# A change to a kernel

A Trainium2 kernel in Tile. Each change is traced through the code before it is run; then its result is given, and at the end why.

## The inputs

From the reference program:

~~~python
D_MODEL = 1024
BATCH = 1
SEQ = 1024
DEPTH = 1
HEAD_DIM = 64
BLK = 128
A_GROUPS = ((128, 1), (512, 4), (2048, 16))
A_HEADS = 4
B_Q_HEADS = 8
B_KV_HEADS = 2
B_WINDOW = 128
C_HEADS = 4
N_BRANCH = 3
NUM_BUCKETS = 32
MAX_DISTANCE = max(w for w, _ in A_GROUPS)
D_FF = 4 * D_MODEL
CONV_WIDTH = 3
EPS = 1e-6
A_WIDTH = A_HEADS * HEAD_DIM
B_WIDTH = B_Q_HEADS * HEAD_DIM
C_WIDTH = C_HEADS * HEAD_DIM
B_GROUP = B_Q_HEADS // B_KV_HEADS
N_A_GROUP_HEADS = len(A_GROUPS) * A_HEADS
N_BIAS_HEADS = N_A_GROUP_HEADS + B_Q_HEADS
A_QKV_COLS = 3 * N_A_GROUP_HEADS * HEAD_DIM
B_Q_COLS = B_WIDTH
B_KV_COLS = 2 * B_KV_HEADS * HEAD_DIM
C_QKV_COLS = 3 * C_WIDTH
GATE_COLS = N_BRANCH * D_MODEL
OFF_B_Q = A_QKV_COLS
OFF_B_KV = OFF_B_Q + B_Q_COLS
OFF_C = OFF_B_KV + B_KV_COLS
OFF_GATE = OFF_C + C_QKV_COLS
IN_COLS = OFF_GATE + GATE_COLS
SCALE = HEAD_DIM ** -0.5
kernel_name = 'hybrid_dilated_swa_stickbreak_convffn'
_drawn_inputs = setup_inputs
def setup_inputs(seed: int = 0) -> dict:
    key = jax.random.key(seed)
    ks = jax.random.split(key, 17)
    def nrm(k, shape, scale):
        return jax.random.normal(k, shape, jnp.float32) * scale
    def gain(k):
        return 1.0 + nrm(k, (DEPTH, D_MODEL), 0.1)
    return {
        'x': nrm(ks[0], (BATCH, SEQ, D_MODEL), 1.0),
        'rel_bias': nrm(ks[1], (NUM_BUCKETS, N_BIAS_HEADS), 0.5),
        'attn_pre_norm': gain(ks[2]),
        'w_in': nrm(ks[3], (DEPTH, D_MODEL, IN_COLS), D_MODEL ** -0.5),
        'b_gate': nrm(ks[4], (DEPTH, N_BRANCH, D_MODEL), 0.1),
        'sinks': nrm(ks[5], (DEPTH, B_Q_HEADS), 0.5),
        'w_br_a': nrm(ks[6], (DEPTH, A_WIDTH, D_MODEL), A_WIDTH ** -0.5),
        'w_br_b': nrm(ks[7], (DEPTH, B_WIDTH, D_MODEL), B_WIDTH ** -0.5),
        'w_br_c': nrm(ks[8], (DEPTH, C_WIDTH, D_MODEL), C_WIDTH ** -0.5),
        'w_out': nrm(ks[9], (DEPTH, D_MODEL, D_MODEL), D_MODEL ** -0.5),
        'attn_post_norm': gain(ks[10]),
        'ffn_pre_norm': gain(ks[11]),
        'w_up': nrm(ks[12], (DEPTH, D_MODEL, 2 * D_FF), D_MODEL ** -0.5),
        'conv_w': nrm(ks[13], (DEPTH, CONV_WIDTH, 2 * D_FF), CONV_WIDTH ** -0.5),
        'conv_b': nrm(ks[14], (DEPTH, 2 * D_FF), 0.02),
        'w_down': nrm(ks[15], (DEPTH, D_FF, D_MODEL), D_FF ** -0.5),
        'ffn_post_norm': gain(ks[16]),
    }
def setup_inputs(seed=0):
    import zlib
    import numpy as np
    out = dict(_drawn_inputs(seed))
    spreads = {}
    factors = {'sinks': 8.0, 'conv_b': 3.48}
    for name, (base, spread) in spreads.items():
        noise = np.random.default_rng([zlib.crc32(name.encode()), seed]).standard_normal(out[name].shape)
        drawn = base * np.exp(spread * noise) if base else spread * noise
        out[name] = __import__('jax').numpy.asarray(drawn.astype(out[name].dtype))
    for name, factor in factors.items():
        out[name] = (out[name] * factor).astype(out[name].dtype)
    return out
~~~

## The kernel

This version passes the check below. Parts that the changes do not touch are left out, as marked.

~~~python
import math
from contextlib import ExitStack
import numpy as np
import concourse.bass as bass
import concourse.tile as tile
from concourse import mybir
from concourse._compat import with_exitstack
F32 = mybir.dt.float32
F32R = mybir.dt.float32r
BF16 = mybir.dt.bfloat16
AF = mybir.ActivationFunctionType
ALU = mybir.AluOpType
PSUM = bass.MemoryType.PSUM
DRAM = bass.MemoryType.DRAM
P = 128
T = 1024
D = 1024
KT = D // P
DFF = 4096
NB = T // P
EPS = 1e-6
SCALE = 0.125
NEG = -3.0e38
A_DIL = (1, 4, 16)
OFF_AQ, OFF_AK, OFF_AV = 0, 768, 1536
OFF_BQ, OFF_BK, OFF_BV = 2304, 2816, 2944
OFF_CQ, OFF_CK, OFF_CV = 3072, 3328, 3584
OFF_G = 3840
NBUCKET = 32
MAX_DISTANCE = 2048
C_NEG, C_L, C_NL, C_ID, C_SEL = 0, 128, 256, 384, 512
N_Q, N_K = 12, 9
C_COLS = 512 + 3 * 128
def t5_bucket(dist):
    half = NBUCKET // 2
    nf = np.maximum(dist, 1).astype(np.float32)
    big = half + (
        np.log(nf / np.float32(half)) / np.float32(math.log(MAX_DISTANCE / half)) * np.float32(half)
    ).astype(np.int32)
    return np.where(dist < half, dist, np.minimum(big, NBUCKET - 1))
# ... lines 41 to 61 left out
def decoder_kernel(ctx, tc, x, rel_bias, attn_pre, w_in, b_gate, sinks, w_br_a, w_br_b, w_br_c,
# ... lines 63 to 68 left out
    const = ctx.enter_context(tc.tile_pool(name="const", bufs=1))
    mb = ExitStack()
    mbuf = mb.enter_context(tc.tile_pool(name="mbuf", bufs=1))
    scratch = ctx.enter_context(tc.tile_pool(name="scratch", bufs=1, space=DRAM))
    wa = ctx.enter_context(tc.tile_pool(name="wa", bufs=2, side="right"))
    psd = ctx.enter_context(tc.tile_pool(name="psd", bufs=3, space=PSUM))
    nc.scalar.preload_act_table_set("natural_log_exp_and_others")
    ident = const.tile([P, P], F32, name="ident")
    grow = const.tile([KT, P], F32, name="grow")
    nc.scalar.dma_start(grow, attn_pre.rearrange("o (c p) -> (o c) p", p=P))
    nc.scalar.dma_start(ident, consts[:, C_ID : C_ID + P])
    half = const.tile([P, 8], F32, name="half")
    nc.vector.memset(half, -0.5)
    q_d = scratch.tile([N_Q, 2, P, T], F32, name="q_d")
    k_d = scratch.tile([N_K, 4, P, T], F32, name="k_d")
    v_d = scratch.tile([9, P, NB, P], F32, name="v_d")
    gate_d = scratch.tile([3 * KT, P, T], F32, name="gate_d")
    x1_d = scratch.tile([T, D], F32, name="x1_d")
    g_d = scratch.tile([DFF, T], F32, name="g_d")
    def dram_bc(v):
        return bass.AP(v.tensor, v.offset, [[0, P], [1, v.shape[-1]]])
    def rstd_of(pool, ss, tag):
        ms = pool.tile([P, 1], F32, tag=tag + "m", name="ms", bufs=4)
        nc.vector.tensor_scalar(ms, ss, 1.0 / D, EPS, op0=ALU.mult, op1=ALU.add)
        rs = pool.tile([P, 1], F32, tag=tag + "r", name="rs", bufs=4)
        nc.gpsimd.tensor_tensor(rs, ms, half[:, 0:1], op=ALU.pow)
        return rs
    def split(hi, lo, src, scale=1.0):
        nc.scalar.activation(hi, src, AF.Copy, scale=scale)
        if isinstance(scale, float) and scale == 1.0:
            nc.vector.tensor_tensor(lo, src, hi.bitcast(F32), op=ALU.subtract)
        else:
            nc.vector.scalar_tensor_tensor(lo, src, scale, hi.bitcast(F32), op0=ALU.mult, op1=ALU.subtract)
    def sub(o, a, b):
        nc.vector.tensor_tensor(o, a, b, op=ALU.subtract)
    def add(o, a, b):
        nc.vector.tensor_tensor(o, a, b, op=ALU.add)
    ordered = False
    def pe(ins):
        return tc.keep_in_program_order(ins) if ordered else ins
    PASSES = ((0, 0), (0, 1), (1, 0))
    def mm3_steps(ps, st, mv, nk, start=True, stop=True, **kw):
        n = 0
        for k in range(nk):
            for a, b in PASSES:
                pe(nc.tensor.matmul(ps, st(a, k), mv(b, k), start=start and n == 0, stop=stop and n == 3 * nk - 1, **kw))
                n += 1
            yield
    def mm3(*args, **kw):
        for _ in mm3_steps(*args, **kw):
            pass
    def tok(n):
        return slice(512 * n, 512 * n + 512)
    def load_cols(pool, w, c):
        t = pool.tile([P, KT, P], F32, tag="raw", name="w_raw")
        nc.sync.dma_start(t, w[:, c * P : c * P + P].rearrange("(k p) c -> p k c", p=P))
        return t[:, 0:4], t[:, 4:8]
    def put(got, name, src, pool, bufs):
        t = pool.tile([P, 2, 4, P], F32R, tag="hl", name="w_hl", bufs=bufs)
        split(t[:, 0], t[:, 1], src)
        got[name] = lambda part, k: t[:, part, k, :]
    def weights_first(halves):
        a11, a12 = halves
        got = {"A": (a11, a12)}
        put(got, "P1", a11, wa, 4)
        put(got, "P2", a12, wa, 4)
        return got
    def weights_rest(S, w, c, got, begin):
        a11, a12 = got["A"]
        a21, a22 = load_cols(S.ws, w, c)
        s1 = S.ws.tile([P, 4, P], F32, tag="s1", name="s1", bufs=1)
        s2 = S.ws.tile([P, 4, P], F32, tag="s2", name="s2", bufs=1)
# ... lines 141 to 162 left out
    CH = dict(start=False, skip_group_check=True)
    class Strassen:
        def __init__(self, w, pairs, bank_b, bank_d):
            self.w, self.pairs, self.bank_b, self.bank_d = w, pairs, bank_b, bank_d
            self.bank_c, self.reload = bank_b, True
            self.B, self.raw, self.got, self.begun = {}, {}, [], []
        def mv(self, name):
            t = self.B[name]
            return lambda part, k: t[:, part, k, :]
        def load(self, f, pool=wa):
            self.raw[f] = load_cols(pool, self.w, self.pairs[f][0])
        def weights(self):
            f = len(self.got)
            if f not in self.raw:
                self.load(f)
            self.got.append(weights_first(self.raw[f]))
        def rest_steps(self, f):
            return weights_rest(self, self.w, self.pairs[f][1], self.got[f], f == 0)
        def rest(self, f):
            for _ in self.rest_steps(f):
                pass
        def first_steps(self, f):
            W = self.got[f]
            a = psd.tile([P, 512], F32, tag="d", name="st_a")
            b = self.bank_b("st_b")
            self.begun.append((a, b))
            yield from mm3_steps(a, W["P1"], self.mv("11"), 4)
            yield from mm3_steps(b, W["P2"], self.mv("21"), 4)
        def first(self):
            for _ in self.first_steps(len(self.begun)):
                pass
# ... lines 194 to 224 left out
        def run(self, ubuf, last=None, early=None):
            n = len(self.pairs)
            for f in range(n):
                if len(self.begun) <= f:
                    self.first()
                    if f == n - 3 and early:
                        early()
                    if f == n - 1 and last:
                        last()
                if f + 1 < n:
                    self.rest(f + 1)
                if f + 2 < len(self.got) and self.reload:
                    self.got[f + 2]["A"] = load_cols(wa, self.w, self.pairs[f + 2][0])
                elif len(self.got) <= f + 2 < n:
# ... lines 239 to 242 left out
    def operand(S, hbuf, name, t4="WP"):
        pool, tag = {"T2": (mbuf, "HA"), "T1": (hbuf, "HB"), "T3": (hbuf, "HC"),
                     "T4": (mbuf, t4), "22": (mbuf, "M1")}[name]
        S.B[name] = pool.tile([P, 2, 4, 512], F32R, tag=tag, name="b" + name)
# ... lines 247 to 249 left out
        def put_b(name, src):
            split(S.B[name][:, 0, ks, cols], S.B[name][:, 1, ks, cols], src)
        def t1(eng=nc.gpsimd):
            eng.tensor_tensor(f11, f12, f11, op=ALU.subtract)
            put_b("T1", f11)
        def t23(eng=nc.gpsimd):
            eng.tensor_tensor(f12, f22, f12, op=ALU.subtract)
            put_b("22", f22)
            sub(f11, f22, f11)
            put_b("T2", f11)
            put_b("T3", f12)
        def t4(eng=nc.vector):
            eng.tensor_tensor(f21, f21, f11, op=ALU.subtract)
            put_b("T4", f21)
        return t1, t23, t4
    p1a = ExitStack()
    hbuf = p1a.enter_context(tc.tile_pool(name="hbuf", bufs=1))
    b0x = ExitStack()
    b0 = b0x.enter_context(tc.tile_pool(name="b0", bufs=1, side="right"))
    psx = ExitStack()
    psz = psx.enter_context(tc.tile_pool(name="psz", bufs=2, space=PSUM))
    psb = ExitStack()
    pse = psb.enter_context(tc.tile_pool(name="pse", bufs=3, space=PSUM))
    wbx = ExitStack()
    wb = wbx.enter_context(tc.tile_pool(name="wb", bufs=2))
    ws = wbx.enter_context(tc.tile_pool(name="ws", bufs=2))
    def bank_d(name):
        return psd.tile([P, 512], F32, tag="d", name=name)
    def bank_z(name):
        return psz.tile([P, 512], F32, tag="z", name=name)
    QA, KA, VA = OFF_AQ // P, OFF_AK // P, OFF_AV // P
    QB, KB, VB = OFF_BQ // P, OFF_BK // P, OFF_BV // P
    QC, KC, VC, GT = OFF_CQ // P, OFF_CK // P, OFF_CV // P, OFF_G // P
# ... lines 283 to 286 left out
    proj = Strassen(w_in, pairs, lambda name: pse.tile([P, 512], F32, tag="e", name=name), bank_z)
    proj.wb, proj.ws = wb, ws
    proj.bank_c, proj.reload = bank_z, False
    xts = [mbuf.tile([P, 4, D], F32, tag="HA" if n == 0 else "WP", name=f"x{n}") for n in range(2)]
    xts = [xts[tt // 4][:, tt % 4, :] for tt in range(NB)]
# ... lines 292 to 296 left out
    junk = hbuf.tile([P, 2, D], F32, tag="HB", name="junk")
    g_attn = const.tile([P, KT], F32, name="g_attn")
    ps = bank_z("ps_g0")
    pe(nc.tensor.transpose(ps[:, :KT], grow, ident[:KT, :KT]))
    nc.vector.tensor_copy(g_attn, ps[:, :KT])
    proj.B["11"] = b0.tile([P, 2, 4, 512], F32R, name="b11")
    proj.B["21"] = b0.tile([P, 2, 4, 512], F32R, name="b21")
    hfs = [mbuf.tile([P, KT, 512], F32, tag=t, name=f"hf{n}") for n, t in enumerate(("HD", "M0"))]
    def rms(tt):
        ss = wb.tile([P, 1], F32, tag="ss", name="ss", bufs=8)
        nc.scalar.activation(junk[:, tt % 2], xts[tt], AF.Square, accum_out=ss)
        rs = rstd_of(wb, ss, "a")
        nc.vector.tensor_scalar(xts[tt], xts[tt], rs, None, op0=ALU.mult)
    def to_channels(grp, k):
        ps = bank_z("ps_xT")
        for i in range(4):
            pe(nc.tensor.transpose(ps[:, i * P : i * P + P], xts[4 * grp + i][:, k * P : k * P + P], ident))
        return ps
    def copy_channels(grp, k):
        nc.scalar.activation(hfs[grp][:, k, :], to_channels(grp, k), AF.Copy, scale=g_attn[:, k : k + 1])
    def first_operand(k, direct):
        hi, lo = (proj.B["11" if k < 4 else "21"][:, part, k % 4] for part in range(2))
        hf = hfs[0][:, k, :]
        if direct:
            split(hi, lo, to_channels(0, k), g_attn[:, k : k + 1])
            nc.gpsimd.tensor_tensor(hf, hi.bitcast(F32), lo.bitcast(F32), op=ALU.add)
        else:
            copy_channels(0, k)
            split(hi, lo, hf)
# ... lines 326 to 331 left out
    def open_operands(*names):
        for name in names:
            if name not in proj.B:
                operand(proj, hbuf, name)
# ... lines 336 to 366 left out
    mixbuf = mbuf.tile([P, 2, 2, T], F32, tag="M0", name="mixbuf")
    rv_d = scratch.tile([20, 384], F32, name="rv_d")
    rep_d = scratch.tile([20, P, 384], F32, name="rep_d")
    pvec = const.tile([P, 3, P], F32, name="pvec")
    sinks_row = const.tile([P, 8], F32, name="sinks_row")
    def init_vectors():
        nc.sync.dma_start(sinks_row, dram_bc(sinks))
        buf = mbuf.tile([P, 4096], F32, tag="HD", name="ibuf")
# ... lines 375 to 385 left out
        for i in range(3):
            n = 24 if i == 0 else P
            ps = bank_z("ps_vec")
            pe(nc.tensor.transpose(ps[:, :n], vrow[:n, i, :], ident[:n, :n]))
            nc.vector.tensor_copy(pvec[:, i, :n], ps[:, :n])
        nc.vector.memset(table[NBUCKET : NBUCKET + 1, :], 1.0)
        for s in range(4):
            h0, nh = 4 * s, (4 if s < 3 else 8)
            ps = bank_z("ps_rv")
            pe(nc.tensor.matmul(ps[:nh, :384], table[:, h0 : h0 + nh], oh[:, s, :], start=True, stop=True))
            rv = buf[:nh, 2560 + 384 * s : 2560 + 384 * s + 384]
            nc.vector.tensor_copy(rv, ps[:nh, :384])
            nc.gpsimd.dma_start(rv_d[h0 : h0 + nh, :], rv)
        nc.gpsimd.dma_start(rep_d, bass.AP(rv_d.tensor, rv_d.offset, [[384, 20], [0, P], [1, 384]]))
# ... lines 400 to 402 left out
    HR = (slice(0, 64), slice(64, 128))
    def dil_of(c):
        for o in (QA, KA, VA):
            if o <= c < o + 6:
                return A_DIL[(c - o) // 2]
        return 1
    def by_residue(t, dil):
        return t.rearrange("p (l r) -> p r l", r=dil)
    QK = [c for pr in pairs for c in pr if c < GT and not (VA <= c < VA + 6 or c == VB or c >= VC)]
    QS = [c for c in QK if c < KA or QB <= c < KB or QC <= c < KC]
    KS = [c for c in QK if c not in QS]
    VS = [c for pr in pairs for c in pr if VA <= c < VA + 6 or c == VB or VC <= c < GT]
# ... lines 415 to 419 left out
        def res(t):
            return t if dil == 1 else t.rearrange("p (r l) -> p r l", r=dil)
# ... lines 422 to 440 left out
    def keep_v(c, u, r):
# ... lines 442 to 447 left out
        for n in range(2):
            ps = bank_z("ps_v")
            for i in range(4):
                b = 4 * n + i
                r, l = divmod(b * P, T // dil)
                t0 = dil * l + r
                pe(nc.tensor.transpose(ps[:, i * P : i * P + P], u[:, t0 : t0 + dil * (P - 1) + 1 : dil], ident))
            nc.vector.tensor_copy(v[:, 4 * n : 4 * n + 4, :], ps.rearrange("p (i c) -> p i c", i=4))
        nc.gpsimd.dma_start(v_d[VS.index(c)], v)
    def keep(f, us):
# ... lines 458 to 460 left out
        if f in (0, 14):
            hst["b"] = mbuf.tile([P, 2, 2, T], F32, tag="HD", name="hst")
# ... lines 463 to 476 left out
    def bias_pair(pool, tag, h0, own_only):
        w = P if own_only else 2 * P
        b = pool.tile([P, 2, 2 * P], F32, tag=tag, name="bias")
        off = rep_d.offset + h0 * P * 384 + (255 if own_only else 127)
        nc.sync.dma_start(b[:, :, :w], bass.AP(rep_d.tensor, off, [[383, P], [P * 384, 2], [1, w]]))
        if own_only:
            nc.vector.memset(b[64:128, :, 0:64], NEG)
        return b
    def load_q(dst, c, cols=slice(0, T), eng=nc.sync, which=None):
        which = slice(0, 2) if which is None else slice(which, which + 1)
        eng.dma_start(dst.bitcast(F32), q_d[QS.index(c), which, :, cols].rearrange("h p t -> p h t"))
    def load_k(dst, c, which, cols=slice(0, T), eng=nc.sync):
        eng.dma_start(dst.bitcast(F32), k_d[KS.index(c), which, :, cols].rearrange("h p t -> p h t"))
    def unit_tiles(odd):
        if odd:
            t = mbuf.tile([P, 4, T], F32R, tag="HA", name="qk")
            q, k, kl = t[:, 0:2], t[:, 2:4], ub.tile([P, 2, T], F32R, tag="kl", name="kl")
        else:
            q = ua.tile([P, 2, T], F32R, tag="q", name="q")
            k4 = ua.tile([P, 4, T], F32R, tag="k", name="k")
            k, kl = k4[:, 0:2], k4[:, 2:4]
        return dict(q=q, k=k, kl=kl)
    def per_head(t):
        return [t[:, hh] for hh in range(2)]
    def load_A(n):
        p, g = divmod(n, 3)
        g = A_ORDER[g]
        u = units_A[n] = unit_tiles(n % 2)
        u["bias"] = bias_pair(ub if n % 2 else ua, "bias", 4 * g + 2 * p, g == 2)
        load_q(u["q"], QA + 2 * g + p)
        load_k(u["k"], KA + 2 * g + p, slice(0, 2))
        load_k(u["kl"], KA + 2 * g + p, slice(2, 4))
        u.update({x: per_head(u[x]) for x in ("q", "k", "kl")})
    def load_A_values(n):
        p, g = divmod(n, 3)
        v = units_A[n]["v"] = (ub if n % 2 else ua).tile([P, NB, P], F32, tag="v", name="v")
        nc.sync.dma_start(v, v_d[VS.index(VA + 2 * A_ORDER[g] + p)])
    A_ORDER = (1, 2, 0)
    units_A, uB, uC = {}, {}, {}
    def load_B_qk(p, cols=slice(0, T)):
        if p == 0:
            t = mbuf.tile([P, 4, T], F32R, tag="HD", name="b_qk")
            uB.update(qk=t, q=per_head(t), k=[t[:, 2], t[:, 2]], kl=[t[:, 3], t[:, 3]])
        load_q(uB["qk"][:, 0:2, cols], QB + p, cols, nc.sync)
        if p % 2 == 0:
            load_k(uB["qk"][:, 2:4, cols], KB, slice(p // 2, 4, 2), cols, nc.sync)
    def bias_B(p):
        return bias_pair(ub if p % 2 else ua, "biasB", 12 + 2 * p, False)
    def load_C(p, n, t):
        for hh in range(2):
            load_q(t["q"][hh].unsqueeze(1), QC + p, tok(n), which=hh)
            for i, x in enumerate(("k", "kl")):
                load_k(t[x][hh].unsqueeze(1), KC + p, slice(2 * i + hh, 2 * i + hh + 1), tok(n))
        nc.sync.dma_start(t["v"], v_d[VS.index(VC + p), :, 4 * n : 4 * n + 4])
        return t
    def first_C():
        u = unit_tiles(0)
        u["v"] = ua.tile([P, NB, P], F32, tag="v", name="v")
        for n in range(2):
            load_q(u["q"][:, :, tok(n)], QC, tok(n))
            for i, x in enumerate(("k", "kl")):
                load_k(u[x][:, :, tok(n)], KC, slice(2 * i, 2 * i + 2), tok(n))
            nc.sync.dma_start(u["v"][:, 4 * n : 4 * n + 4], v_d[VS.index(VC), :, 4 * n : 4 * n + 4])
            half = {x: [u[x][:, hh, tok(n)] for hh in range(2)] for x in ("q", "k", "kl")}
            uC.setdefault(0, []).append(dict(v=u["v"][:, 4 * n : 4 * n + 4], **half))
    proj.post = keep
    first_bias = []
    def last():
        nonlocal ua
        b0x.close()
        ua = pr1.enter_context(tc.tile_pool(name="ua", bufs=1, side="right"))
        load_A(0)
        load_A_values(0)
        first_bias.append(bias_B(0))
    def early():
        load_B_qk(0)
# ... lines 553 to 560 left out
    pso = ps1.enter_context(tc.tile_pool(name="pso", bufs=1, space=PSUM))
    ub = ph1.enter_context(tc.tile_pool(name="ub", bufs=1))
    uB["v"] = wa.tile([P, NB, P], F32, tag="raw", name="b_v")
    nc.sync.dma_start(uB["v"], v_d[VS.index(VB)])
    ap = ph1.enter_context(tc.tile_pool(name="att", bufs=2))
    sm = ph1.enter_context(tc.tile_pool(name="small", bufs=2))
    stage = [ap.tile([P, 512], F32, tag="x", name="stage", bufs=8) for _ in range(2)]
    nc.gpsimd.dma_start(stage[0], consts[:, :512])
    nc.gpsimd.dma_start(stage[1][:64, : 3 * P], consts[:64, C_SEL : C_SEL + 3 * P])
    tri = sm.tile([P, 2, P], F32R, name="tri", bufs=1)
    negd = sm.tile([P, 2, P], F32R, name="negd", bufs=1)
    sel = sm.tile([64, 3, P], F32R, name="sel", bufs=1)
# ... lines 573 to 577 left out
    nsink = sm.tile([P, 8, 2], F32, name="nsink", bufs=1)
    psink = sm.tile([P, 8, 2], F32, name="psink", bufs=1)
# ... lines 580 to 582 left out
    wT = sm.tile([64, 512], F32R, name="wT", bufs=1)
# ... lines 584 to 586 left out
    def open_o(br, tag, half=0):
        t = mbuf.tile([P, 2, 2, T], F32R, tag=tag, name="o_hl")
        for k in range(2):
            for n in range(2):
                o_hl[br, 2 * half + k, n] = [t[:, k, part, tok(n)] for part in range(2)]
    def put_o(br, k, n, src):
        split(*o_hl[br, k, n], src)
    def mm_qk(z, q, k, kl, ss, ms):
        pe(nc.tensor.matmul(z, q[:, ss], k[:, ms], start=True, stop=False))
        pe(nc.tensor.matmul(z, q[:, ss], kl[:, ms], start=False, stop=True))
    def att_C():
        steps = [(p, c, j) for p in range(2) for c in range(4) for j in range(2 * c + 1, -1, -1)]
        banks = {}
        def two(t):
            return t.rearrange("p (h t) -> p h t", h=2)
        def logits(n):
            p, c, j = steps[n]
            c0 = P if j == 2 * c + 1 else 0
            z = two(bank_d("z_c"))
            for hh in range(2):
                for m, x in enumerate(("k", "kl")):
                    pe(nc.tensor.matmul(z[:, hh, c0:], uC[p][j // 4][x][hh][:, j % 4 * P : j % 4 * P + P],
                                     uC[p][c // 2]["q"][hh][:, 256 * (c % 2) + c0 : 256 * (c % 2) + 256],
                                     start=m == 0, stop=m == 1 and j < 2 * c))
                if j >= 2 * c:
                    pe(nc.tensor.matmul(z[:, hh, c0 : c0 + P], negd[:, 0, :], negd[:, 1, :], start=False, stop=True))
            ab = two(ap.tile([P, 512], F32, tag="pT", name="ab", bufs=4))[:, :, c0:]
            sp = [two(t)[:, :, c0:] for t in uC["sp"][n % len(uC["sp"])]]
            z, zs = z[:, :, c0:], two(uC["zs"][n % len(uC["zs"])])[:, :, c0:]
            nc.vector.tensor_copy(zs, z)
            z = zs
            if n % 2 == 0:
                nc.scalar.activation(ab, z, AF.Abs)
                nc.scalar.activation(ab, ab, AF.Exp, scale=-1.0)
            else:
                nc.vector.scalar_tensor_tensor(ab, z, -1.0, z, op0=ALU.mult, op1=ALU.min)
                nc.scalar.activation(ab, ab, AF.Exp)
            nc.scalar.activation(ab, ab, AF.Ln, bias=1.0)
            nc.vector.scalar_tensor_tensor(ab, z, 0.0, ab, op0=ALU.max, op1=ALU.add)
            nc.scalar.activation(sp[0], ab, AF.Copy)
            nc.gpsimd.tensor_tensor(sp[1], ab, sp[0].bitcast(F32), op=ALU.subtract)
            return p, c, j, c0, z, sp
        def weights(n, p, c, j, c0, z, sp):
            if j == 2 * c + 1:
                banks["cum"] = two(pso.tile([P, 512], F32, tag="cum", name="cum"))
            cum, w = banks["cum"][:, :, c0:], z
            for m, part in enumerate(sp):
                pe(nc.tensor.matmul(cum, Lm, part, start=m == 0 and j == 2 * c + 1, stop=True, skip_group_check=True))
            sub(w, z, cum)
            nc.scalar.activation(w, w, AF.Exp)
            return w
        def carry(n, p, c, j, c0, z, sp):
            if j > 0:
                for part in sp:
                    pe(nc.tensor.matmul(banks["cum"][:, :, c0:], NLm, part, start=False, stop=True, skip_group_check=True))
        def values(n, p, c, j, c0, z, sp, w):
            if j == 2 * c + 1:
                banks["o"] = pso.tile([P, 512], F32, tag="o", name="o_c")
            o = banks["o"]
            for hh in range(2):
                pe(nc.tensor.matmul(o[HR[hh], c0:256], uC[p][j // 4]["v"][:, j % 4, HR[hh]], w[:, hh], start=(j == 2 * c + 1), stop=(j == 0),
                                 skip_group_check=True))
            if j == 0:
                if c % 2 == 0:
                    o_c.append((p, c // 2, ap.tile([P, 512], F32, tag="x", name="oc", bufs=8)))
                nc.scalar.copy(o_c[-1][2][:, 256 * (c % 2) : 256 * (c % 2) + 256], o[:, :256])
        live, ws_ = [], []
        for n in range(3):
            live.append(logits(n))
            yield
        for n in range(len(steps)):
            if n > 0:
                carry(n - 1, *live[n - 1])
            ws_.append(weights(n, *live[n]))
            yield
            if n > 0:
                values(n - 1, *live[n - 1], ws_[n - 1])
            if n + 3 < len(steps):
                live.append(logits(n + 3))
            if steps[n] == (0, 3, 2):
                load_C(1, 1, uC[1][1])
            yield
        values(n, *live[n], ws_[n])
    o_c = []
    def att_AB(u, vcol, bias, banded, own, negm, soften, done, otag):
        live, bank = {}, {}
        def scores(n):
            i0 = 2 * n
            ws = [P if own(i) else 2 * P for i in (i0, i0 + 1)]
            ss = []
            for hh in range(2):
                z = psd.tile([P, 2, 2 * P], F32, tag="d", name="z_ab")
                for b in range(2):
                    i, w = i0 + b, ws[b]
                    mm_qk(z[:, b, :w], u["q"][hh], u["k"][hh], u["kl"][hh],
                          slice(i * P, i * P + P), slice((i + 1) * P - w, (i + 1) * P))
                s = ap.tile([P, 2, 2 * P], F32, tag="s", name="s_ab", bufs=3)
                for b in range(2):
                    w = ws[b]
                    boff = 2 * P - w if banded else 0
                    nc.vector.tensor_tensor_reduce(
                        out=s[:, b, :w], in0=z[:, b, :w], in1=bias[:, hh, boff : boff + w], scale=-1.0,
                        scalar=3.0e38, op0=ALU.add, op1=ALU.min, accum_out=negm(hh, i0 + b))
                ss.append(s)
            prs = [ap.tile([P, 2, 2 * P], F32, tag="e", name="pr", bufs=8) for _ in range(2)]
            live[n] = ws, prs, soften(i0, ss, prs, ws)
        def settled(n):
            ws, prs, rest = live[n]
            if rest:
                rest()
        def transposed(n):
            ws, prs, _ = live[n]
            pTs = []
            slots = [(b, c) for b in range(2) for c in range(ws[b] // P)]
            for hh in range(2):
                ps = psz.tile([P, 4, P], F32, tag="z", name="ps_pT")
                for m, (b, c) in enumerate(slots):
                    pe(nc.tensor.transpose(ps[:, m, :], prs[hh][:, b, c * P : c * P + P], ident))
                pT = ap.tile([P, 4, P], F32, tag="pT", name="pT", bufs=4)
                nc.vector.tensor_copy(pT[:, : len(slots), :], ps[:, : len(slots), :])
                pTs.append(pT)
            live[n] = ws, slots, pTs
        def values(n):
            ws, slots, pTs = live.pop(n)
            if n % 2 == 0:
                bank["o"] = pso.tile([P, 512], F32, tag=otag, name="o_ab")
            o = bank["o"]
            for m, (b, c) in enumerate(slots):
                i, nch = 2 * n + b, ws[b] // P
                for hh in range(2):
                    pe(nc.tensor.matmul(o[HR[hh], (i % 4) * P : (i % 4) * P + P],
                                     u["v"][:, i - (nch - 1) + c, vcol(hh) : vcol(hh) + 64], pTs[hh][:, m, :],
                                     start=(c == 0), stop=(c == nch - 1)))
            if n % 2 == 1:
                done(n // 2, o)
        return scores, settled, transposed, values
    a_state = {0: ({}, {}), 1: ({}, {})}
    def att_A(p, g, u):
# ... lines 725 to 727 left out
        st = sm.tile([P, NB, 2, 2], F32, tag="st", name="st", bufs=4)
        def soften(i0, ss, prs, ws):
            for hh in range(2):
                for b, w in enumerate(ws):
                    nc.scalar.activation(prs[hh][:, b, :w], ss[hh][:, b, :w], AF.Exp, scale=-1.0,
                                         bias=st[:, i0 + b, hh, 0:1], accum_out=st[:, i0 + b, hh, 1:2])
        def done(n, o):
            if n == 0:
                num.extend(ap.tile([P, 512], F32, tag="x", name="num", bufs=8) for _ in range(2))
            if g == 0:
                nc.scalar.copy(num[n], o)
                return
            nr, nl = dil // 2, 512 // dil
            for m in range(2):
                nc.scalar.copy(num[m].rearrange("p (l r) -> p r l", r=dil)[:, n * nr : n * nr + nr, :],
                               o.rearrange("p (r l) -> p r l", r=nr)[:, :, m * nl : m * nl + nl])
        parts = att_AB(u, lambda hh: 64 * hh, u["bias"], g != 2,
                       lambda i: g == 2 or (g == 1 and i % 2 == 0) or i == 0,
                       lambda hh, i: st[:, i, hh, 0:1], soften, done, "oab")
        def end():
# ... lines 748 to 750 left out
            sd = scratch.tile([T, 4], F32, name=f"sd{p}{g}")
# ... lines 752 to 759 left out
            by_token = sm.tile([P, NB, 2, 2], F32, tag="stn", name="stn")
# ... lines 761 to 763 left out
    def combine(p):
        stats, nums = a_state[p]
        mn = sm.tile([P, NB, 2], F32, tag="mn", name="mn", bufs=1)
        nc.vector.tensor_tensor(mn, stats[0][:, :, :, 0], stats[1][:, :, :, 0], op=ALU.min)
        nc.vector.tensor_tensor(mn, mn, stats[2][:, :, :, 0], op=ALU.min)
        cg = sm.tile([P, NB, 3, 2], F32, tag="cg", name="cg", bufs=1)
        den = sm.tile([P, NB, 2], F32, tag="den", name="den", bufs=1)
        tmp = sm.tile([P, NB, 2], F32, tag="tmp", name="tmp", bufs=1)
        for g in range(3):
            nc.vector.tensor_tensor(cg[:, :, g, :], mn, stats[g][:, :, :, 0], op=ALU.subtract)
        nc.scalar.activation(cg, cg, AF.Exp)
        for g in range(3):
            d = den if g == 0 else tmp
            nc.vector.tensor_tensor(d, cg[:, :, g, :], stats[g][:, :, :, 1], op=ALU.mult)
            if g > 0:
                nc.vector.tensor_tensor(den, den, tmp, op=ALU.add)
        nc.vector.reciprocal(den, den)
        for g in range(3):
            nc.vector.tensor_tensor(cg[:, :, g, :], cg[:, :, g, :], den, op=ALU.mult)
        yield
        for n in range(2):
            ps = pso.tile([P, 512], F32, tag="cum", name="ps_w")
            for i in range(4):
                pe(nc.tensor.transpose(ps[:6, i * P : i * P + P], cg[:, 4 * n + i].rearrange("a g h -> a (g h)"), ident))
            nc.scalar.copy(wT[0:6], ps[:6])
            nc.vector.tensor_tensor(wT[32:38], ps[:6], wT[0:6].bitcast(F32), op=ALU.subtract)
            yield
            yield
            ob = nums[0][n]
            for g in range(3):
                pw = pso.tile([P, 512], F32, tag="cum", name="pw")
                pe(nc.tensor.matmul(pw, sel[:, g, :], wT, start=True, stop=True))
                nc.vector.tensor_tensor(nums[g][n], pw, nums[g][n], op=ALU.mult)
                if g > 0:
                    nc.vector.tensor_tensor(ob, ob, nums[g][n], op=ALU.add)
                yield
            put_o(0, p, n, ob)
            yield
    def att_B(p, u, biases):
        kv = p // 2
        bias = biases[p]
        nms = {}
        def negm(hh, i):
            if hh == 0 and i % 2 == 0:
                nms["n"] = sm.tile([P, 2, 2], F32, tag="nm", name="nm", bufs=4)
            return nms["n"][:, hh, i % 2 : i % 2 + 1]
        def soften(i0, ss, prs, ws):
            nm, h = nms["n"], slice(2 * p, 2 * p + 2)
            nc.vector.tensor_tensor(nm, nm, nsink[:, h], op=ALU.min)
            es = sm.tile([P, 2, 2], F32, tag="es", name="es", bufs=4)
            add(es, nm, psink[:, h])
            nc.scalar.activation(es, es, AF.Exp)
            l = sm.tile([P, 2, 2], F32, tag="l", name="l", bufs=4)
# ... lines 817 to 820 left out
            def rest():
                add(l, l, es)
                nc.vector.reciprocal(l, l)
                for hh in range(2):
                    for b, w in enumerate(ws):
                        pr = prs[hh][:, b, :w]
                        nc.scalar.activation(pr, pr, AF.Copy, scale=l[:, hh, b : b + 1])
# ... lines 828 to 831 left out
    def load_branch(wb):
        raws = [wa.tile([P, KT, P], F32, tag="raw", name="wb_raw") for _ in range(2)]
        for k in range(2):
            nc.sync.dma_start(raws[k], wb[0][k * P : k * P + P, :].rearrange("p (d c) -> p d c", c=P))
        return raws
    def split_branch(raws):
        ws_ = []
        for dd in range(4):
            w = wa.tile([P, 2, 4, P], F32R, tag="hl", name="wb_hl", bufs=4)
            for k in range(2):
                split(w[:, 0, 2 * k : 2 * k + 2], w[:, 1, 2 * k : 2 * k + 2], raws[k][:, 2 * dd : 2 * dd + 2])
            ws_.append(w)
            yield ws_
    def branch(br, wb, nk, bank, pool, first, raws=None):
        if nk == 2:
            parts = split_branch(raws or load_branch(wb))
        for d in range(KT):
            gates = [pool.tile([P, 512], F32, tag="x", name="gate", bufs=8 if br < 2 else 12) for _ in range(2)]
# ... lines 850 to 855 left out
            else:
                raw = wa.tile([P, KT, P], F32, tag="raw", name="wb_raw")[:, :nk]
                nc.sync.dma_start(raw, wb[0][:, d * P : d * P + P].rearrange("(k p) c -> p k c", p=P))
                w = wa.tile([P, 2, 4, P], F32R, tag="hl", name="wb_hl", bufs=4)
                split(w[:, 0, :nk], w[:, 1, :nk], raw)
                at = lambda part, k, w=w: w[:, part, k, :]
            for n in range(2):
# ... lines 863 to 867 left out
                else:
                    nc.vector.tensor_tensor(gate, pb, gate, op=ALU.mult)
                    (nc.vector if br == 2 and d % 4 == 3 else nc.gpsimd).tensor_tensor(dst, dst, gate, op=ALU.add)
    wo_t = {}
    def load_wo(pool, tag, kp):
        t = pool.tile([P, 2, 2, D], F32R, tag=tag, name=f"wo{kp}")
        for k in range(2):
            raw = wa.tile([P, KT, P], F32, tag="raw", name="wo_raw")
            rf = raw.rearrange("p a b -> p (a b)")
            r0 = (2 * kp + k) * P
            nc.sync.dma_start(rf, w_out[r0 : r0 + P, :])
            split(t[:, k, 0, :], t[:, k, 1, :], rf)
            yield
        wo_t[kp] = t
    def all_wo(places):
        for pool, tag in places:
            yield from load_wo(pool, tag, len(wo_t))
# ... lines 885 to 887 left out
    class Stream:
        def __init__(self, n, make, scored, valued):
            self.n, self.make, self.scored, self.valued, self.units = n, make, scored, valued, {}
        def scores(self, k):
            u, n = divmod(k, 4)
            if u < self.n:
                if n == 0:
                    self.units[u] = self.make(u)
                self.units[u][0](n)
                self.scored(u, n)
        def settled(self, k):
            self.units[k // 4][1](k % 4)
        def transposed(self, k):
            self.units[k // 4][2](k % 4)
        def values(self, k):
            u, n = divmod(k, 4)
            self.units[u][3](n)
            if n == 3:
                self.units.pop(u)[4]()
                self.valued(u)
    biases = {0: first_bias[0]}
    def scored_A(u, n):
        if n == 3 and u + 2 < 6:
            load_A(u + 2)
    def valued_A(u):
        if u + 2 < 6:
            load_A_values(u + 2)
        if u == 4:
            first_C()
    def scored_B(p, n):
        if p < 3 and n > 0:
            load_B_qk(p + 1, slice(256 * (n - 1), 256 * n if n < 3 else T))
            if n == 1:
                biases[p + 1] = bias_B(p + 1)
# ... lines 922 to 925 left out
    def stream_C():
        sp = [pool.tile([P, 2, 512], F32R, tag=tag, name="sp") for pool, tag in ((ub, "kl"), (ub, "v"))]
        sp = [[t[:, 0], t[:, 1]] for t in sp]
        sp += [[ap.tile([P, 512], F32R, tag="e", name="sp", bufs=8) for _ in range(2)] for _ in range(2)]
        zs = [pool.tile([P, 512], F32, tag=tag, name="zs") for pool in (ua, ub) for tag in ("bias", "biasB")]
        zs.append(ap.tile([P, 512], F32, tag="s", name="zs", bufs=3))
        uC.update(sp=sp, zs=zs)
        h0 = {x: [ap.tile([P, 512], F32R, tag=tag, name=x + "h", bufs=b) for tag, b in tags] for x, tags in
              dict(q=(("e", 8), ("e", 8)), k=(("e", 8), ("e", 8)), kl=(("s", 3), ("s", 3))).items()}
        h0["v"] = ap.tile([P, 4, P], F32, tag="pT", name="vh", bufs=4)
        uC[1] = [load_C(1, 0, h0), uC[0][1]]
        yield from att_C()
    def fills():
        yield from branch(1, w_br_b, 4, bank_z, ap, True)
        for _ in late:
            pass
        wo_early = all_wo(((mbuf, "M0"), (mbuf, "M1")))
        for n, _ in enumerate(branch(0, w_br_a, 2, bank_z, ap, False)):
            if n % 4 == 3:
                next(wo_early, None)
            yield
        for _ in wo_early:
            pass
    turn = 0
    def then():
        nonlocal turn
        turn += 11
        while turn >= 9:
            turn -= 9
            next(fill, None)
    ordered = True
    for k in range(2):
        sa.scores(k)
        sb.scores(k)
    side = iter(())
    for k in range(24):
# ... lines 962 to 964 left out
        if both:
            sb.settled(k)
        sa.transposed(k)
        next(side, None)
        sa.scores(k + 2)
        if both:
            sb.transposed(k)
            sb.scores(k + 2)
        next(side, None)
        sa.values(k)
        if both:
            sb.values(k)
        next(side, None)
    ordered = False
    merged += [mbuf.tile([P, KT, 512], F32, tag=t, name=f"merged{n}") for n, t in enumerate(("HD", "HA"))]
    sc, fill = stream_C(), fills()
    next(sc, None)
    then()
    late = combine(1)
    for n, _ in enumerate(sc):
        then()
        next(late, None)
    for _ in fill:
        pass
    raws_c = load_branch(w_br_c)
    open_o(2, "WP")
    for p, qh, ob in o_c:
        put_o(2, p, qh, ob)
    ph1.close()
    ps1.close()
    psx.close()
    pr1.close()
    px2 = ExitStack()
    gp = px2.enter_context(tc.tile_pool(name="gp", bufs=12, side="right"))
    pse = ctx.enter_context(tc.tile_pool(name="pse2", bufs=5, space=PSUM))
    def bank_e(name):
        return pse.tile([P, 512], F32, tag="e", name=name)
    hbuf = mb.enter_context(tc.tile_pool(name="hbuf2", bufs=1))
    wo = all_wo(((hbuf, "HB"), (hbuf, "HC")))
    for n, _ in enumerate(branch(2, w_br_c, 2, bank_d, gp, False, raws_c)):
        if n % 4 == 3:
            next(wo, None)
# ... lines 1007 to 1010 left out
    b0 = b0x.enter_context(tc.tile_pool(name="b02", bufs=1, side="right"))
    up = Strassen(w_up, [(f, DFF // P + f) for f in range(DFF // P)], bank_e, bank_e)
    up.B["11"] = b0.tile([P, 2, 4, 512], F32R, name="b11")
    up.B["21"] = b0.tile([P, 2, 4, 512], F32R, name="b21")
    p3 = ExitStack()
    yp = p3.enter_context(tc.tile_pool(name="yp", bufs=2))
    p3m = ExitStack()
    mp = p3m.enter_context(tc.tile_pool(name="mp", bufs=3))
    gpost = yp.tile([P, D], F32, name="gpost", bufs=1)
    nc.gpsimd.dma_start(gpost, dram_bc(attn_post))
    gpre = yp.tile([P, D], F32, name="gpre", bufs=1)
    nc.gpsimd.dma_start(gpre, dram_bc(ffn_pre))
    hfs = []
    def out_proj(tt, order=range(KT), last=False):
# ... lines 1025 to 1027 left out
        for kh in range(2):
            t = mp.tile([P, 2, 4, P], F32R, tag="mhl", name="m_hl", bufs=3)
# ... lines 1030 to 1040 left out
    def residual(tt, ys):
        n, i = tt // 4, tt % 4
        cols = slice(i * P, i * P + P)
        if i == 0:
            hfs.append(mbuf.tile([P, KT, 512], F32, tag="WP" if n == 0 else "HD", name=f"hf{n}"))
        hf = hfs[n]
        xt = yp.tile([P, D], F32, tag="xt", name="xt3")
        nc.gpsimd.dma_start(xt, x[tt * P : tt * P + P, :])
        ss = yp.tile([P, 2], F32, tag="ss", name="ss3", bufs=4)
        y = yp.tile([P, D], F32, tag="y", name="y3")
# ... lines 1051 to 1058 left out
        s2 = yp.tile([P, 1], F32, tag="s2", name="s2", bufs=4)
# ... lines 1060 to 1063 left out
        for kh in range(2):
            ps = bank_e("ps_hT") if tt == NB - 1 else bank_d("ps_hT")
            for k in range(4):
                pe(nc.tensor.transpose(ps[:, k * P : k * P + P], y[:, (4 * kh + k) * P : (4 * kh + k + 1) * P], ident))
            pv_ = ps.rearrange("p (k t) -> p k t", k=4)
            nc.scalar.copy(hf[:, 4 * kh : 4 * kh + 4, cols], pv_)
            if n == 0:
# ... lines 1071 to 1087 left out
    def build(*tts):
        for tt in tts:
            for go in operand_build(up, hfs, slice(0, 4), slice(P * (tt - 4), P * (tt - 3))):
                go()
# ... lines 1092 to 1094 left out
    up.ws = wsx.enter_context(tc.tile_pool(name="ws2", bufs=2))
# ... lines 1096 to 1108 left out
    NF = DFF // P
    wsx.close()
    p3.close()
    up.wb = mb.enter_context(tc.tile_pool(name="wb2", bufs=6))
    up.ws = mb.enter_context(tc.tile_pool(name="ws3", bufs=2))
    for _ in rest0:
        pass
    ubuf = mbuf.tile([P, 2, 2, T], F32, tag="WP", name="ubuf")
    ybuf = mbuf.tile([P, 2, 2, T], F32, tag="HD", name="ybuf")
    def conv_glu(f, us):
        ys = []
        for r in range(2):
            c, src, y = r * NF + f, us[r], ybuf[:, f % 2, r, :]
            nc.scalar.activation(y, src, AF.Identity, scale=cw[2][:, c : c + 1], bias=cb[:, c : c + 1])
            for d in (1, 2):
                nc.vector.scalar_tensor_tensor(y[:, d:], src[:, : T - d], cw[2 - d][:, c : c + 1], y[:, d:],
                                               op0=ALU.mult, op1=ALU.add)
            ys.append(y)
        nc.scalar.activation(ys[0], ys[0], AF.Gelu_apprx_tanh)
        nc.vector.tensor_tensor(ys[0], ys[0], ys[1], op=ALU.mult)
        nc.gpsimd.dma_start(g_d[f * P : f * P + P, :], ys[0])
    p4ax = []
    def open_p4a():
        b0x.close()
        p4ax.append(ctx.enter_context(tc.tile_pool(name="p4a", bufs=2, side="right")))
# ... lines 1134 to 1137 left out
    p4 = ctx.enter_context(tc.tile_pool(name="p4", bufs=2))
    NK = NF // 2
    yq, res = {}, []
    ahead = False
    def load_q(src, q, kk, tag):
        if ahead and kk % 8 >= 4:
            tag = "rc" if tag == "ra" else "rd"
        pool = p4 if tag in ("rc", "rd") else p4a if kk % 4 else wa
        t = pool.tile([P, 2, 512], F32, tag="raw" if tag in ("ra", "rb") else tag, name=tag)
        r0 = q[0] * (DFF // 2) + kk * P
        nc.sync.dma_start(t, src[r0 : r0 + 2 * P, tok(q[1])].rearrange("(a p) c -> p a c", p=P))
        return t
    def A(q, kk, tag):
        return load_q(g_d, (q[1], q[0]), kk, tag)
    def B(q, kk, tag):
        return load_q(w_down, q, kk, tag)
    def down_product(banks, make, start, stagger=0, side=iter(())):
        def step(kk, e, hl, ms):
            sh, th = hl
            for m in ms:
                for n, (a, b) in enumerate(PASSES):
                    f0 = kk == 0 and e == 0 and n == 0
                    pe(nc.tensor.matmul(banks[m], sh[:, a, m * P : m * P + P], th[:, b], start=start and f0,
                                     stop=kk == NK - 2 and e == 1 and n == 2, skip_group_check=not start))
        held = []
        for kk in range(0, NK, 2):
            s, t = make(kk)
            for e in range(2):
                hl = []
                for src, name in ((s, "sh"), (t, "th")):
                    o = (p4a if kk % 4 else wa).tile([P, 2, 512], F32R, tag="hl", name=name, bufs=4)
# ... lines 1169 to 1179 left out
    def run(*args):
        for _ in down_product(*args):
            pass
    def p2_ops(kk):
        return A((0, 1), kk, "ra"), B((1, 0), kk, "rb")
    def p1_ops(kk):
        return A((0, 0), kk, "ra"), B((0, 0), kk, "rb")
    def p5_ops(kk):
        s, t = res[0][:, kk : kk + 2], res[1][:, kk : kk + 2]
        add(s, A((1, 0), kk, "ra"), A((1, 1), kk, "rc"))
        sub(t, B((0, 1), kk, "rb"), B((0, 0), kk, "rd"))
        return s, t
    def p6_ops(kk):
        s, t = res[0][:, kk : kk + 2], res[1][:, kk : kk + 2]
        sub(s, s, A((0, 0), kk, "ra"))
        sub(t, B((1, 1), kk, "rb"), t)
        return s, t
    def p3_ops(kk):
        s = A((0, 1), kk, "ra")
        sub(s, s, res[0][:, kk : kk + 2])
        return s, B((1, 1), kk, "rb")
    def p7_ops(kk):
        s, t = A((1, 1), kk, "ra"), B((0, 0), kk, "rb")
        sub(s, s, res[0][:, kk : kk + 2])
        sub(t, res[1][:, kk : kk + 2], t)
        return s, t
    def p4_ops(kk):
        t = B((1, 0), kk, "rb")
        sub(t, t, res[1][:, kk : kk + 2])
        return A((1, 1), kk, "ra"), t
    def finish(n, m):
        rows = slice((4 * n + m) * P, (4 * n + m + 1) * P)
        parts = [yq[f"{n + 1}{c + 1}"][:, m, :] for c in range(2)]
        ss = p4.tile([P, 2], F32, tag="ss", name="ssf", bufs=4)
        y = p4.tile([P, D], F32, tag="y", name="yf", bufs=4)
        xt = p4.tile([P, D], F32, tag="xt", name="x1r", bufs=4)
# ... lines 1216 to 1219 left out
        ms = p4.tile([P, 1], F32, tag="fm", name="ms", bufs=4)
# ... lines 1221 to 1225 left out
        rs = p4.tile([P, 1], F32, tag="fr", name="rs", bufs=4)
        nc.gpsimd.tensor_tensor(rs, ms, half[:, 0:1], op=ALU.pow)
        for e in (1 - c, c):
            src = parts[c] if e == c else y[:, tok(e)]
            if e == c and 4 * n + m < NB - 1:
                nc.scalar.activation(y[:, tok(e)], src, AF.Copy, scale=rs)
                nc.gpsimd.tensor_tensor(y[:, tok(e)], y[:, tok(e)], xt[:, tok(e)], op=ALU.add)
# ... lines 1233 to 1236 left out
    def four(names):
        return [bank_d(n) if n == "d" else bank_e(n) for n in names]
    bb = four("eeee")
    run(bb, p2_ops, True)
    for q in ("11", "12", "21", "22"):
        yq[q] = p4.tile([P, 4, 512], F32, name=f"y{q}", bufs=1)
    for n in "st":
        res.append(p4.tile([P, NK, 512], F32, name=n + "_res", bufs=1))
    gf = p4.tile([P, D], F32, name="gf", bufs=1)
# ... lines 1246 to 1256 left out
    ahead = True
    run(ba, p6_ops, False)
    for m in range(4):
        nc.scalar.copy(yq["12"][:, m], ba[m])
    firsts = [finish(0, m) for m in range(4)]
    ends = [finish(1, m) for m in range(4)]
    def spaced(todo, before, between):
        for _ in range(before):
            yield
        for e in todo:
            next(e)
            for _ in range(between):
                yield
    run(bb, p3_ops, False, 0, spaced(firsts, 2, 3))
    def first_half():
        for m in range(4):
            add(yq["12"][:, m], yq["12"][:, m], bb[m])
            yield
        yield from spaced(firsts[:2], 2, 5)
    run(ba, p7_ops, False, 0, first_half())
    bb = four("eeee")
    def second_half():
        yield from spaced(firsts[2:], 0, 2)
        for m in range(4):
            add(yq["22"][:, m], yq["22"][:, m], ba[m])
            nc.scalar.copy(yq["21"][:, m], ba[m])
            yield
        for e in ends:
            next(e)
            yield
# ... lines 1287 to 1289 left out
_INS = ['x', 'rel_bias', 'attn_pre_norm', 'w_in', 'b_gate', 'sinks', 'w_br_a', 'w_br_b', 'w_br_c', 'w_out',
        'attn_post_norm', 'ffn_pre_norm', 'w_up', 'conv_w', 'conv_b', 'w_down', 'ffn_post_norm']
_OUTS = [((1, T, D), 'float32')]
def kernel(**inputs):
    import concourse.bacc as _bacc
    from concourse.bass_utils import run_bass_kernel_spmd as _run
    nc = _bacc.Bacc("TRN2", target_bir_lowering=False, num_devices=1)
    consts, onehot = shape_constants()
    feed = {n: np.ascontiguousarray(inputs[n]) for n in _INS}
    feed["consts"], feed["onehot"] = consts, onehot
    arrays, args = {}, []
    for name, a in feed.items():
        arrays[f"in_{name}_dram"] = a
        args.append(nc.dram_tensor(f"in_{name}_dram", a.shape, mybir.dt.from_np(a.dtype), kind="ExternalInput").ap())
    for i, (shape, dtype) in enumerate(_OUTS):
        args.append(nc.dram_tensor(f"out_{i}_dram", shape, mybir.dt.from_np(np.dtype(dtype)), kind="ExternalOutput").ap())
# ... lines 1306 to 1310 left out
~~~

## The check

Each version is built for the chip and then run in the instruction-level simulator with its race detector on. The run must end, and the outputs must be finite and agree with the reference within bounds. A version can fail by a data race, a semaphore race, a deadlock, NaN or inf, wrong values, a read of memory that it has not written, or a refusal by the build. The simulator fills memory that was never written with NaN and refuses most reads of bytes that still belong to an earlier tile. Tile gives a tile its slot at its first write; tiles of one tag take their slots in the order in which the code first writes them, while other ready work may be reordered; a deadlock over slots is found when the kernel is built. The race detector takes semaphore waits and drains, with what follows from them, as order. Queue order serves between TensorE's matmuls and transposes, except in the row-tile case below; on another engine it does not order a compute instruction's write after an earlier compute instruction's read, whatever the distance. It also counts as data races, when nothing orders them, two engines on one PSUM bank and 32-partition quadrant, reads included; two matmuls from different row tiles of one tiling mode into one bank and quadrant; and two Pool instructions in which different Q7 cores both read or both write the same 16 partitions, the cores being counted from each operand's start partition. A wait on an engine's compute instruction covers its earlier compute instructions. Most reads of SBUF or PSUM bytes last written under another tensor's name are refused, padding included.

## Change 1, to the kernel above

~~~diff
--- before.py
+++ after.py
@@ -659,14 +659,16 @@
                 carry(n - 1, *live[n - 1])
             ws_.append(weights(n, *live[n]))
             yield
-            if n > 0:
-                values(n - 1, *live[n - 1], ws_[n - 1])
+            if n > 0 and n % 2 == 0:
+                for m in (n - 2, n - 1):
+                    values(m, *live[m], ws_[m])
             if n + 3 < len(steps):
                 live.append(logits(n + 3))
             if steps[n] == (0, 3, 2):
                 load_C(1, 1, uC[1][1])
             yield
-        values(n, *live[n], ws_[n])
+        for m in (n - 1, n):
+            values(m, *live[m], ws_[m])
     o_c = []
     def att_AB(u, vcol, bias, banded, own, negm, soften, done, otag):
         live, bank = {}, {}
@@ -975,7 +977,6 @@
         if both:
             sb.values(k)
         next(side, None)
-    ordered = False
     merged += [mbuf.tile([P, KT, 512], F32, tag=t, name=f"merged{n}") for n, t in enumerate(("HD", "HA"))]
     sc, fill = stream_C(), fills()
     next(sc, None)
@@ -986,6 +987,7 @@
         next(late, None)
     for _ in fill:
         pass
+    ordered = False
     raws_c = load_branch(w_br_c)
     open_o(2, "WP")
     for p, qh, ob in o_c:
~~~

### Trace

1. Hunks in order.
   - Hunk 1 (`att_C`): `values` runs in pairs at even `n`, and the tail runs two. It touches PSUM tag "o" in `pso`, the `zs` tiles (holding `w`), the `v` halves and `load_C(1, 1, uC[1][1])`.
   - Hunk 2 removes `ordered = False` before `stream_C`/`fills`.
   - Hunk 3 puts it after the fill loop. TensorE instructions of the whole C phase, the branches that `fills` runs and `combine(1)` now pass through `tc.keep_in_program_order`.

2. Is every step valued once? `steps` has 2*(2+4+6+8) = 40 entries. n=2 values 0, 1; n=18 values 16, 17; n=38 values 36, 37; the tail has n=39 and values 38, 39. `ws_[n-1]` is already appended at each call. Coverage is complete and in order.

3. Is a `w` overwritten before its late read? `w` is `z`, which is `zs[n % 5]` (four from "bias"/"biasB", plus one "s"). `logits(n + 3)` writes slot (n-2)%5.
   - At even n, `values(n-2)` is issued just before it.
   - At odd n, say 3, `logits(6)` writes slot 1, and step 1 was valued at n=2.
   - At n=17, slot 0 is rewritten by `logits(20)`, and step 15 was valued at n=16.

   The tile dependencies see reader then writer, so five buffers are enough. `sp[(n - 1) % 4]` is last read by `weights(n - 1)` or `carry(n - 1)`, neither of which moved.

4. Does `load_C(1, 1, uC[1][1])` overwrite `v` too early? `uC[1][1]` is `uC[0][1]`. (0, 3, 2) is step 17: c=3 begins at 12 with j=7. Steps 12..15 read `v` with j//4 = 1; 14 and 15 are valued at n=16. Pending 16 and 17 have j=3, 2 and read half 0. The q and k reads up to step 19 were issued by `logits(19)` at n=16. The early-load suspicion falls away.

5. Bank "o", bufs=1: groups end at steps 1, 5, 11, 19, all odd, so each pair stays within one group. `nc.scalar.copy(o_c[-1][2]...)` precedes the next group's first write, and the TensorE order agrees with that sequence.

6. Now the ordering. `pe` reads `ordered` when called, so generators resumed after hunk 2 see True. Which tags of this phase are shared by interleaved generators? `banks["cum"]` comes from `pso.tile([P, 512], F32, tag="cum", name="cum")`. `combine` also takes `pso.tile([P, 512], F32, tag="cum", name="ps_w")` and `name="pw"`. `pso` has `bufs=1`: one slot for all three names.

7. The driver by hand: `next(sc, None)` stops after `logits(0)`; then `late = combine(1)`, and each trip resumes `sc`, then `then()`, then `late`.
   - Trip 0: `logits(1)`; `late` runs its VectorE/ScalarE part to its first yield.
   - Trip 1: `logits(2)`; `late` writes `ps_w` by four transposes, evacuates it to `wT`, yields.
   - Trip 2: `weights(0)`, j=1=2c+1, allocates "cum" and writes it with two matmuls; `late` passes its second bare yield.
   - Trip 3: n=0 goes on with `logits(3)`; `late` reaches `pe(nc.tensor.matmul(pw, sel[:, g, :], wT, start=True, stop=True))`, g=0.
   - Trip 4: `carry(0)` matmuls into `banks["cum"]`, then `weights(1)` matmuls into it and `sub(w, z, cum)` reads it.

8. Does the `ps_w` use at trip 1 conflict? Its readers (`nc.scalar.copy`, the subtract) depend on nothing later, so the slot frees for "cum" at trip 2.

9. Does `pw` at trip 3 get the slot? The slot belongs to the C tile of (p=0, c=0) until all of its accessors end, `carry(0)` and `weights(1)` of trip 4 among them. Those are TensorE instructions written after the `pw` matmul. With `ordered` True they may not precede it. So `pw` waits for the release of "cum", the release waits for `carry(0)`, and `carry(0)` waits behind `pw`: a cycle. With `ordered` False, `carry(0)` and `weights(1)` could be scheduled ahead of the waiting `pw`, which closed this in the earlier text.

10. Could `fills` drain `late` elsewhere and avoid this? `for _ in late` follows `branch(1, ...)`, whose yields are left out. By trip 3 `then()` has made six `next(fill)` calls at most (turn 11, 22, 33, 44, 55 over 9 each). `late` resumes only after the first `then()`, so `pw` is avoided only if all of it drained before `weights(0)`. The loop over `KT` = 8 with two gates per d makes that implausible. The same collision would recur for later `pw` tiles.

11. Weighing: the paired `values` is sound in buffers, banks and counts. The moved `ordered = False` makes TensorE program order contradict the single "cum" slot shared by `att_C` and `combine(1)`. The cycle holds on every schedule and no data is at issue before it. The forecast is a slot deadlock, found when the kernel is built.

Verdict before the run: it deadlocks (chance of passing: 5 in 100).

### Result

The version deadlocked.

~~~text
DeadlockException: Deadlock detected!
Tile wb_hl_6719 (needed by I-6720, InstActivation from kernel.py::97) is waiting for a slot of tag 'hl' of pool 'wa' (bufs=4); all of that tag's slots are held by wb_hl_6221, wb_hl_6369, wb_hl_6499, wb_hl_6617.
Tile wb_raw_6953 (needed by I-6954, InstDMACopy from kernel.py::860) is waiting for a slot of tag 'raw' of pool 'wa' (bufs=2); all of that tag's slots are held by wb_raw_6717, wb_raw_6827.
Tile gate_6364 (needed by I-6366, InstDMACopy from kernel.py::853) is waiting for a slot of tag 'x' of pool 'att' (bufs=8); all of that tag's slots are held by gate_6216, gate_6363, num_5678, num_5679, num_5943, num_5944, num_6124, num_6125.
Tile pw_6321 (needed by I-6322, InstMatmult from kernel.py::797) is waiting for a slot of tag 'cum' of pool 'pso' (bufs=1); all of that tag's slots are held by cum_6290.
If the tiles on a line above must be live at the same time, raise bufs= for their tag or give some of them another tag.
  line 1308, in kernel: with tile.TileContext(nc) as tc:
~~~

## Trying a fix

Step 9 holds: pw_6321 (I-6322) is its `pw`, and cum_6290 is the C tile holding the one "cum" slot. The hl, raw and x waits likely follow behind that matmul. `combine(1)` needs a separate slot; "oab" is idle once `att_A` ends, whereas `combine(0)` must stay on "cum".

~~~diff
--- before.py
+++ after.py
@@ -785,5 +785,5 @@
         yield
         for n in range(2):
-            ps = pso.tile([P, 512], F32, tag="cum", name="ps_w")
+            ps = pso.tile([P, 512], F32, tag="oab" if p else "cum", name="ps_w")
             for i in range(4):
                 pe(nc.tensor.transpose(ps[:6, i * P : i * P + P], cg[:, 4 * n + i].rearrange("a g h -> a (g h)"), ident))
@@ -794,5 +794,5 @@
             ob = nums[0][n]
             for g in range(3):
-                pw = pso.tile([P, 512], F32, tag="cum", name="pw")
+                pw = pso.tile([P, 512], F32, tag="oab" if p else "cum", name="pw")
                 pe(nc.tensor.matmul(pw, sel[:, g, :], wT, start=True, stop=True))
                 nc.vector.tensor_tensor(nums[g][n], pw, nums[g][n], op=ALU.mult)
~~~

No `pw` of `combine(1)` then waits for a C sum, and each is read before the next is written. No tag or bank is added. In tag "x", six `num` tiles and two gates fill eight slots, but three `num` tiles are finished in code order before the first `oc` at n=2. The left-out branch and `att_B` lines are the remaining risk, as another slot order could surface; passing remains likely. Chance of passing: 85 in 100.

The patched version passed the check.

The run confirms that a separate slot for `combine(1)` ends the deadlock; on a chip the patched version was not run. The patch cures the fault for the check and keeps all of change 1. That `combine(0)` must stay on "cum" is not shown: its call is in left-out lines and no run moved it. The claim rests on the inference that it runs beside `att_A`, whose `o_ab` holds "oab" between calls. The two replaced lines were tested only together.

## Why change 1 failed

The deciding rule, from the code and the message: a slot is released only when all accessors of its tile have run. Under a kept TensorE order, if no other slot of the tag can come free and such an accessor is a TensorE instruction written after the matmul that waits for the slot, or depends on one, the release can never come. Before the change, `ordered = False` stood ahead of `stream_C`, so `carry` and `weights` matmuls were free to go ahead of the waiting `pw`.

On a chip. The build stops while the instructions are being ordered, so no program exists and nothing reaches a chip.

The trace in hindsight. Steps 6 to 9 hold and decided it. Step 10 is loose where it dismisses an early drain of `late`: that rested on left-out lines of `branch`. The message settles the doubt, since `pw` was met while a "cum" tile of C was live; it does not show which step of C had opened that tile. The patched version keeps the paired `values` and the moved `ordered = False`, and it passed, which agrees with steps 2 to 5.

To carry over. When TensorE instructions of interleaved generators are put under a kept program order, check every tag whose slots two generators share. When a TensorE instruction waits for such a slot, at least one tile that holds a slot must be able to finish without any TensorE instruction written later, either as its accessor or as something that an accessor waits for. Accessors on other engines may be written later if they depend neither on the instruction that waits nor on any such later one.
